# A change to a kernel

A Trainium2 kernel in raw Bass. Each change is traced through the code before it is run; then its result is given, and at the end why.

## The inputs

From the reference program:

~~~python
D_MODEL = 1024
BATCH = 1
SEQ = 512
DEPTH = 1
GDN_HEADS = 8
GDN_DK = 128
GDN_DV = 128
SSD_HEADS = 16
SSD_HEADDIM = 64
SSD_GROUPS = 2
SSD_STATE = 128
CONV_K = 4
CHUNK = 64
D_FF = 2816
FFN_CONV_K = 3
EPS = 1e-6
GDN_QK = GDN_HEADS * GDN_DK
GDN_V = GDN_HEADS * GDN_DV
SSD_D = SSD_HEADS * SSD_HEADDIM
SSD_BC = SSD_GROUPS * SSD_STATE
SSD_HPG = SSD_HEADS // SSD_GROUPS
MIX_WIDTH = GDN_V + SSD_D
GDN_CONV_CH = 2 * GDN_QK + GDN_V
SSD_CONV_CH = SSD_D + 2 * SSD_BC
IN_SPLITS = (GDN_QK, GDN_QK, GDN_V, GDN_V, GDN_HEADS, GDN_HEADS,
             SSD_D, SSD_D, SSD_BC, SSD_BC, SSD_HEADS)
D_IN_PROJ = sum(IN_SPLITS)
DEPTH_2 = 2
Q_BLOCK = 128
NORM_EPS = 1e-6
SB_HEADS = 8
SB_HEAD_DIM = 64
SB_WIDTH = SB_HEADS * SB_HEAD_DIM
POOL_WINDOWS = (2, 4, 8, 16)
POOL_GROUPS = len(POOL_WINDOWS)
POOL_WIDTH = D_MODEL - SB_WIDTH
POOL_GROUP_DIM = POOL_WIDTH // POOL_GROUPS
EVEN_IN_WIDTH = 3 * SB_WIDTH + POOL_WIDTH
EVEN_MIX_WIDTH = SB_WIDTH + POOL_WIDTH
GLA_HEADS = 4
def setup_inputs(seed=0):
    out = dict(first_inputs(seed))
    for name, value in second_inputs(seed + 1).items():
        if name != "x":
            out[name + "_2"] = value
    return out
def setup_inputs(seed=0):
    import zlib
    import numpy as np
    out = dict(_drawn_inputs(seed))
    spreads = {}
    factors = {'ffn_conv_b': 2.775,
     'mix_norm_even_2': 5.283,
     'sb_q_gain_2': 8.0,
     'sb_k_gain_2': 8.0,
     'mix_norm_odd_2': 4.386,
     'gla_b_a_2': 26.933,
     'gla_o_gain_2': 23.639,
     'ffn_norm_2': 4.37,
     'ffn_conv_b_2': 8.0}
    for name, (base, spread) in spreads.items():
        noise = np.random.default_rng([zlib.crc32(name.encode()), seed]).standard_normal(out[name].shape)
        drawn = base * np.exp(spread * noise) if base else spread * noise
        out[name] = __import__('jax').numpy.asarray(drawn.astype(out[name].dtype))
    for name, factor in factors.items():
        out[name] = (out[name] * factor).astype(out[name].dtype)
    return out
~~~

## The kernel

This version passes the check below. Parts that the changes do not touch are left out, as marked.

~~~python
from contextlib import ExitStack
import numpy as np
import concourse.bass as bass
from concourse import mybir
F32 = mybir.dt.float32
F32R = mybir.dt.float32r
ALU = mybir.AluOpType
ACT = mybir.ActivationFunctionType
P = 128
S = 512
D = 1024
KD = D // P
# ... lines 13 to 37 left out
def program(nc, x_in, w8, w11, par_in, cst_in, small_in, out, plan):
    cols = columns()
    ctx = ExitStack()
    with ctx:
# ... lines 42 to 65 left out
        ident, ones, upper, lower, halves = (cst[:, k * P:(k + 1) * P] for k in range(5))
# ... lines 67 to 87 left out
        for at0 in (0, 8, 16):
            first_weights[at0] = [tuple(place(f"first_{n}{at0}_{j}", KD * P, FREE + (at0 + 4 * j + 2 * m) * TILE, F32R)
                                        for m, n in enumerate(("hi", "lo"))) for j in range(2)]
        acc = [ctx.enter_context(nc.psum_tensor(f"acc{j}", [P, S], F32)) for j in range(2)]
        bank = [ctx.enter_context(nc.psum_tensor(f"bank{j}", [P, S], F32)) for j in range(2, 8)]
        ss = bank[0]
        sems = {}
        def sem(name):
            if name not in sems:
                sems[name] = ctx.enter_context(nc.semaphore(name))
            return sems[name]
        params_in, small_loaded, x_loaded = sem("params_in"), sem("small_loaded"), [sem(f"x_loaded{j}") for j in range(KD // 2)]
        raw_in = [sem(f"raw_in{j}") for j in range(RAW)]
        w_hi_ready, w_lo_ready = sem("w_hi_ready"), sem("w_lo_ready")
        unit_done = sem("unit_done")
        acc_read = sem("acc_read")
        sq_ready, sq_summed, rms_ready = sem("sq_ready"), sem("sq_summed"), sem("rms_ready")
        sq_added = sem("sq_added")
        hn_ready, hh_ready, h_ready = sem("hn_ready"), sem("hh_ready"), sem("h_ready")
        tap_ready, conv_step = sem("tap_ready"), sem("conv_step")
        silu_ready, prod_ready, fh_ready, f_ready = (sem(n) for n in ("silu_ready", "prod_ready", "fh_ready", "f_ready"))
        scaled = sem("scaled")
        x_ready = sem("x_ready")
        ln_ready = sem("ln_ready")
        out_stored = sem("out_stored")
        constants_ready = sem("constants_ready")
        NORM_COLUMNS, ALL_PARAMS = 9, 16 * 9
        assert cols.start["eps"] == 0 and cols.start["g_pre_mix"] == 1
        def log_exp(act):
            nc.scalar.preload_act_table_set("natural_log_exp_and_others")
        def load_units(sp, src, n0, u0, count):
            kt = src.shape[2] // P
            def group(n0, u0, size, i):
                for j in range(size):
                    u, unit = u0 + j, n0 + j if i is None else i * RAW + (n0 + j)
                    if u >= RAW:
                        sp.wait_ge(w_lo_ready, at(u - RAW + 1, i, RAW))
                    sp.dma_start(raw[u % RAW][:, 0:kt * P],
                                 src[bass.ds(unit, 1), :, :].rearrange("a p c -> p (a c)")
                                 ).then_inc(raw_in[u % RAW], 16)
            head = count % RAW + (RAW if u0 == 0 else 0)
            group(n0, u0, head, None)
            with sp.Fori(0, (count - head) // RAW) as i:
                group(n0 + head, u0 + head, RAW, i)
        def split_hi(act, u, i, per, kt, first=None, behind=SPLIT):
            hi = whi[u % SPLIT] if first is None else first[0]
            act.wait_ge(raw_in[u % RAW], at(16 * (u // RAW + 1), i, 16 * per // RAW))
            if u >= behind and first is None:
                act.wait_ge(unit_done, at(u - behind + 1, i, per))
            nc.scalar.activation(hi[:, 0:kt * P], raw[u % RAW][:, 0:kt * P], ACT.Copy).then_inc(w_hi_ready, 1)
        def split_lo(dve, u, i, per, kt, first=None, behind=SPLIT):
            hi, lo = (whi[u % SPLIT], wlo[u % SPLIT]) if first is None else first
            dve.wait_ge(w_hi_ready, at(u + 1, i, per))
            nc.vector.tensor_tensor(lo[:, 0:kt * P], raw[u % RAW][:, 0:kt * P],
                                    hi[:, 0:kt * P].bitcast(F32), ALU.subtract).then_inc(w_lo_ready, 1)
        def last_splits(split, eng, u, j, kt, nxt):
            if nxt is None:
                split(eng, u, None, 0, kt)
            elif j == 2:
                for m in range(2):
                    split(eng, u + m, None, 0, kt, nxt[m])
            else:
                split(eng, u + 1, None, 0, kt, None, 2 * SPLIT)
        def next_splits(split, eng, c):
            split(eng, c["u"] + 3, None, 0, KD, None, 2 * SPLIT)
            if c["fan"] == 3:
                split(eng, c["u"] + 4, None, 0, KD)
        def accum(c, j):
            spare = c["spare"]
            return spare[j] if j < len(spare) else acc[(c["t"] + j) % 2]
# ... lines 158 to 163 stand in the diff
            pe.wait_ge(w_lo_ready, u0 + n)
            for k in range(KD):
                pe.wait_ge(ready[0], ready[1] + k + 1)
                for j in range(n):
                    a, (wh, wl) = c["spare"][j], (x[:, k * P:(k + 1) * P] for x in w[j])
                    nc.tensor.matmul(a[:, :], wh, tile(hi, k), start=k == 0, stop=False)
                    nc.tensor.matmul(a[:, :], wh, tile(lo, k), start=False, stop=False)
                    last = nc.tensor.matmul(a[:, :], wl, tile(hi, k), start=False, stop=k == KD - 1)
                    if k == KD - 1:
                        last.then_inc(unit_done, 1)
                if after and k in after:
                    after[k]()
        def multiply(pe, u, t, i, per, per_t, kt, hi, lo, start=True, stop=True, ready=None, part=None, c=None):
            w, a, m = u % SPLIT, acc[t % 2], None
            if c and u - c["u"] < len(c["spare"]) + 2:
                m = u - c["u"]
                a = accum(c, m)
            if not part:
                pe.wait_ge(w_lo_ready, at(u + 1, i, per))
                if m is not None:
                    pe.wait_ge(acc_read, c["t"])
                elif start and t >= 2:
                    pe.wait_ge(acc_read, at(t - 1, i, per_t))
            for k in range(kt) if part is None else range(kt * part // 4, kt * (part + 1) // 4):
                if ready:
                    pe.wait_ge(ready[0], ready[1] + k + 1)
                wh, wl = whi[w][:, k * P:(k + 1) * P], wlo[w][:, k * P:(k + 1) * P]
                nc.tensor.matmul(a[:, :], wh, tile(hi, k), start=start and k == 0, stop=False)
                nc.tensor.matmul(a[:, :], wh, tile(lo, k), start=False, stop=False)
                last = nc.tensor.matmul(a[:, :], wl, tile(hi, k), start=False, stop=stop and k == kt - 1)
            if part in (None, 3):
                last.then_inc(unit_done, 1)
        def rms_act(act, summed, r, width):
            act.wait_ge(sq_summed, summed)
            nc.scalar.activation(ln[:, :], ss[:, :], ACT.Ln, scale=1.0 / width, bias=col("eps")).then_inc(ln_ready, 1)
            act.wait_ge(ln_ready, r + 1)
            nc.scalar.activation(rs[:, :], ln[:, :], ACT.Exp, scale=-0.5).then_inc(rms_ready, 1)
        def norm_pe(pe, c):
            pe.wait_ge(params_in, 32)
            pe.wait_ge(sq_added, c["add"] + KD - 1)
            nc.tensor.matmul(ss[:, :], ones, hn[0][:, :], start=True, stop=True).then_inc(sq_summed, 1)
        NARROW = 32
        early = [tuple(place(f"early_{n}{j}", KD * P, FREE + (24 + 4 * j + 2 * m) * TILE, F32R)
                       for m, n in enumerate(("hi", "lo"))) for j in range(2)]
        tab_w = place("tab_w", KD * NARROW, FREE + 17 * TILE)
        normed_x = place("normed_x", KD * S, FREE + 40 * TILE)
        fold = place("fold", NARROW, FREE + 16 * TILE)
        def norm_act(act, c, made):
            for k in range(KD):
                act.wait_ge(*made(k))
                square(act, c, tile(X, k), k, sq, hn[0])
            split_hi(act, 0, None, 0, KD, early[0])
            act.wait_ge(params_in, 32)
            rms_act(act, c["ssum"] + 1, c["rms"], D)
            split_hi(act, 1, None, 0, KD, early[1])
            for k in range(KD):
                act.wait_ge(hn_ready, c["hn"] + k + 1)
                nc.scalar.activation(tile(HH, k), tile(normed_x, k), ACT.Copy).then_inc(hh_ready, 1)
            split_hi(act, 2, None, 0, KD, None, 2 * SPLIT)
        def norm_dve(dve, c, gain):
            for k in range(1, KD):
                dve.wait_ge(sq_ready, c["sq"] + k + 1)
                if k > 1:
                    dve.wait_ge(sq_added, c["add"] + k - 1)
                nc.vector.tensor_tensor(hn[0][:, :], hn[0][:, :], sq[k % 2][:, :], ALU.add).then_inc(sq_added, 1)
            split_lo(dve, 0, None, 0, KD, early[0])
# ... lines 230 to 264 left out
        def squares_pe(pe, c, total):
            pe.wait_ge(sq_added, c["add"] + KD - 2)
            nc.tensor.matmul(ss[:, :], ones, total[:, :], start=True, stop=False).then_inc(sq_summed, 1)
        def last_square_pe(pe, c, buffers):
            pe.wait_ge(sq_ready, c["sq"] + KD)
            nc.tensor.matmul(ss[:, :], ones, buffers[(KD - 1) % 2][:, :], start=False, stop=True).then_inc(sq_summed, 1)
# ... lines 271 to 286 left out
        def later_pe(pe, c, k0=POOLED, k1=KD):
            for k in range(k0, k1):
                pe.wait_ge(sq_ready, c["sq"] + k + 1)
                nc.tensor.matmul(ss[:, :], ones, tile(squares, k), start=k == POOLED, stop=False).then_inc(sq_summed, 1)
# ... lines 291 to 293 left out
            nc.tensor.matmul(ss[:, :], ones, tile(squares, 0), start=False, stop=True).then_inc(sq_summed, 1)
        def scale(dve, c, j, i=None, per=0, u=None):
# ... lines 296 to 298 left out
            a = accum(c, j)
# ... lines 300 to 324 left out
        def up_act(act, c):
            u0, t0, p0 = c["u"], c["t"], c["pair"]
            def body(g, i):
                def n(base, per):
                    return at(base + per * g, i, per)
                for j in range(4):
                    u, p = u0 + 4 * g + j, p0 + 2 * g + j // 2
                    act.wait_ge(unit_done, n(u0 + j + 1, 4))
                    if g or j == 3:
                        split_hi(act, u + 2, i, 4, HALF if g == KF // 2 - 1 and j >= 2 else KD)
                    act.wait_ge(scaled, n(c["scaled"] + j + 1, 4))
                    if p >= 2:
                        act.wait_ge(f_ready, n(p0 + j // 2 - 1, 2))
                    k = n((c["ffn"] * 2 * KF + j) * 4, 16)
                    w = (lambda m: col("ffn", k + m)) if i is None else (lambda m: dcol("ffn", k + m))
                    a = accum(c, 4 * g + j)
                    nc.scalar.activation(taps[j][:, :], a[:, :], ACT.Identity, scale=w(2), bias=w(3)).then_inc(tap_ready, 1)
                    if g == 0 and j == 1 and c["fan"] == 2:
                        split_hi(act, u0 + 4, None, 0, KD)
                    if j % 2:
                        act.wait_ge(acc_read, n(t0 + j, 4))
                        nc.scalar.activation(taps[j - 1][:, :], taps[j - 1][:, :], ACT.Silu).then_inc(silu_ready, 1)
                        act.wait_ge(prod_ready, n(p0 + j // 2 + 1, 2))
                        pair = n(j // 2, 2)
                        o = tile(FH, pair) if i is None else dtile(FH, pair)
                        nc.scalar.activation(o, taps[j - 1][:, :], ACT.Copy).then_inc(fh_ready, 1)
            groups(act, KF // 2, body, 2)
        def up_dve(dve, c):
            u0, t0 = c["u"], c["t"]
            def body(g, i):
                def n(base, per):
                    return at(base + per * g, i, per)
                for j in range(4):
                    scale(dve, c, 4 * g + j, i, 4)
                    if g or j == 3 or (j == 2 and c["fan"] == 2):
                        split_lo(dve, u0 + 4 * g + j + 2, i, 4, HALF if g == KF // 2 - 1 and j >= 2 else KD)
                    a = accum(c, 4 * g + j)
                    k = n((c["ffn"] * 2 * KF + j) * 4, 16)
                    w = (lambda m: col("ffn", k + m)) if i is None else (lambda m: dcol("ffn", k + m))
                    dve.wait_ge(tap_ready, n(c["tap"] + j + 1, 4))
                    nc.vector.scalar_tensor_tensor(out=taps[j][:, 1:S], in0=a[:, 0:S - 1], scalar=w(1),
                                                   in1=taps[j][:, 1:S], op0=ALU.mult,
                                                   op1=ALU.add).then_inc(conv_step, 1)
                    dve.wait_ge(conv_step, n(c["conv"] + j + 1, 4))
                    nc.vector.scalar_tensor_tensor(out=taps[j][:, 2:S], in0=a[:, 0:S - 2], scalar=w(0),
                                                   in1=taps[j][:, 2:S], op0=ALU.mult,
                                                   op1=ALU.add).then_inc(acc_read, 1)
            groups(dve, KF // 2, body, 2)
        def up_pool(pool, c):
            t0, p0 = c["t"], c["pair"]
            def body(g, i):
                def n(base, per):
                    return at(base + per * g, i, per)
                for b in range(2):
                    pool.wait_ge(silu_ready, n(p0 + b + 1, 2))
                    pool.wait_ge(acc_read, n(t0 + 2 * b + 2, 4))
                    nc.gpsimd.tensor_tensor(taps[2 * b][:, :], taps[2 * b][:, :], taps[2 * b + 1][:, :],
                                            ALU.mult).then_inc(prod_ready, 1)
                    pool.wait_ge(fh_ready, n(p0 + b + 1, 2))
                    pair = n(b, 2)
                    o, h = (tile(FL, pair), tile(FH, pair)) if i is None else (dtile(FL, pair), dtile(FH, pair))
                    nc.gpsimd.tensor_tensor(o, taps[2 * b][:, :], h.bitcast(F32), ALU.subtract).then_inc(f_ready, 1)
            groups(pool, KF // 2, body, 2)
        def up_pe(pe, c):
            u0, t0 = c["u"], c["t"]
            def body(g, i):
                if g == 0:
                    first_units(pe, c)
# ... lines 393 to 398 stand in the diff
            if c["norm"]["ahead"]:
                fan(pe, c, HH, HL, (h_ready, c["h"] - KD), {KD - 2: lambda: squares_pe(pe, c["norm"], hn[0])})
                last_square_pe(pe, c["norm"], sq)
                return
            pe.wait_ge(w_lo_ready, c["u"] + 1)
            busy(c["spare"][0], c["first"][0][0], 18)
            fan(pe, c, HH, HL, (h_ready, c["h"] - KD), {KD - 2: lambda: later_pe(pe, c["norm"], POOLED, KD - 1)})
            later_pe(pe, c["norm"], KD - 1)
        def back_pe(pe, c, kt, units, hi, lo, ready, square=False, first=None, begun=0):
            u0, t0 = c["u"], c["t"]
            per = 4 // units
            def body(g, i):
                for j in range(4):
                    h = j % units
                    multiply(pe, u0 + 4 * g + j, t0 + per * g + j // units, i, 4, per, kt,
                             hi[h] if isinstance(hi, tuple) else hi[:, h * kt * S:(h + 1) * kt * S],
                             lo[h] if isinstance(lo, tuple) else lo[:, h * kt * S:(h + 1) * kt * S],
                             start=h == 0, stop=h == units - 1,
                             ready=(ready[0], ready[1] + h * kt) if g == 0 and j < max(units, begun) else None,
                             part=3 if g == 0 and j < begun else None)
                    if first and g == 0 and j == 0:
                        first()
                    if square and g == 2 * units - 1 and j == 2:
                        squares_pe(pe, c, hn[0])
            groups(pe, 2 * units, body)
            if square:
                last_square_pe(pe, c, sq)
        def back_act(act, c, kt, units, kt_next, y=None, ahead=None):
            log_exp(act)
            def body(g, i):
                for j in range(4):
                    act.wait_ge(unit_done, at(c["u"] + 4 * g + j + 1, i, 4))
                    k = 4 * g // units + j // units
                    if y and j % 2:
                        square(act, c, acc[(c["t"] + k) % 2][:, :], k, sq, hn[0])
                    u, last = c["u"] + 4 * g + j + 2, g == 2 * units - 1 and j >= 2
                    if last and ahead and j == 3:
                        continue
                    if last and kt_next:
                        last_splits(split_hi, act, u, j, kt_next, c["next_first"])
                    elif not last:
                        split_hi(act, u, i, 4, kt)
                    if ahead and (j + 1) % units == 0:
                        ahead_act(act, *ahead, k)
            groups(act, 2 * units, body, 2 * units - 1 if y or ahead else 1)
        def back_dve(dve, c, kt, units, kt_next, dst=None, ahead=None):
            per = 4 // units
            def body(g, i):
                for j in range(4):
                    if (j + 1) % units == 0:
                        t, k = c["t"] + per * g + j // units, at(per * g + j // units, i, per)
                        x, y = (tile if i is None else dtile)(X, k), dst and (tile if i is None else dtile)(dst, k)
                        dve.wait_ge(unit_done, at(c["u"] + 4 * g + j + 1, i, 4))
                        if dst:
                            dve.wait_ge(sq_ready, at(c["sq"] + per * g + j // units + 1, i, per))
                            nc.vector.tensor_copy(y, acc[t % 2][:, :]).then_inc(acc_read, 1)
                        else:
                            nc.vector.tensor_tensor(x, x, acc[t % 2][:, :], ALU.add).then_inc(acc_read, 1)
                    u, last = c["u"] + 4 * g + j + 2, g == 2 * units - 1 and j >= 2
                    if last and ahead and j == 3:
                        continue
                    if last and kt_next:
                        last_splits(split_lo, dve, u, j, kt_next, c["next_first"])
                    elif not last:
                        split_lo(dve, u, i, 4, kt)
                    if ahead and (j + 1) % units == 0:
                        later_low(dve, *ahead, 4 * g // units + j // units)
# ... lines 466 to 489 left out
        def gla_act(act, c):
            u0, t0 = c["u"], c["t"]
            def read(j, out, func=ACT.Copy, scale=1.0, rows=P):
# ... lines 493 to 496 left out
                nc.scalar.activation(out, accum(c, j)[0:rows, :], func, scale=scale).then_inc(acc_read, 1)
# ... lines 498 to 551 left out
            nc.scalar.activation(tile(gla_r, KD - 1), accum(c, R0 + KD - 1)[:, :], ACT.Silu).then_inc(acc_read, 1)
# ... lines 553 to 562 left out
        def gla_dve(dve, c):
            u0, t0 = c["u"], c["t"]
# ... lines 565 to 568 left out
            def kdec(h):
                dve.wait_ge(g_exp, 2 * h + 1)
                dve.wait_ge(acc_read, t0 + K0 + h + 1)
# ... lines 572 to 619 left out
            def gate(k):
                dve.wait_ge(g_sq, k + 1)
                dve.wait_ge(acc_read, t0 + R0 + k + 1)
# ... lines 623 to 658 left out
        def gla_pool(pool, c):
            pool.wait_ge(acc_read, c["t"] + 1)
# ... lines 661 to 667 left out
        def gla_pe(pe, c):
            u0, t0 = c["u"], c["t"]
            def mult(j):
                multiply(pe, u0 + j, t0 + j, None, 0, 0, KD, HH, HL, c=c)
# ... lines 672 to 680 left out
            def gate(h):
                pe.wait_ge(acc_read, t0 + 1)
# ... lines 683 to 691 left out
            def turn_v(j):
                pe.wait_ge(acc_read, t0 + V0 + j + 1)
# ... lines 694 to 723 left out
            def head_sums(h):
                for k in range(2 * h, 2 * h + 2):
                    pe.wait_ge(g_sq, k + 1)
                    nc.tensor.matmul(bank[h][:, :], ones, gla_sq[k][:, :], start=k % 2 == 0, stop=k % 2 == 1).then_inc(g_sum, 1)
            for j in range(2 * GH):
                if j == 2 * GH - 2:
                    head_sums(0)
                    head_sums(1)
                    for part in range(4):
                        multiply(pe, u0 + R0 + j, t0 + R0 + j, None, 0, 0, KD, HH, HL, c=c, part=part)
# ... lines 734 to 794 left out
        def sb_act(act, c):
            u0, t0 = c["u"], c["t"]
            def read(j, out, turned=0):
# ... lines 798 to 803 left out
                nc.scalar.activation(out, accum(c, j)[:, :], ACT.Copy).then_inc(acc_read, 1)
# ... lines 805 to 807 left out
            def read_qk(m):
# ... lines 809 to 813 left out
                act.wait_ge(acc_read, t0 + 8 + m + 1)
# ... lines 815 to 866 left out
        def sb_dve(dve, c):
            u0, t0 = c["u"], c["t"]
# ... lines 869 to 960 left out
        def sb_pool(pool, c):
            step = 0
            for g in range(4):
                src, win = tile(sb_xb, g), tile(sb_win, g % 2)
                pool.wait_ge(acc_read, c["t"] + 4 + g + 1)
# ... lines 966 to 989 left out
        def sb_pe(pe, c):
            u0, t0 = c["u"], c["t"]
            def mult(j):
                multiply(pe, u0 + j, t0 + j, None, 0, 0, KD, HH, HL, c=c)
# ... lines 994 to 1049 left out
            def turn_v(j):
                pe.wait_ge(acc_read, t0 + j + 1)
# ... lines 1052 to 1111 left out
        NC, NH = S // P, 8
# ... lines 1113 to 1137 left out
        conv_out = scratch1("conv_out", 4)
        l_tab, l_arg, l_soft = (place("l_" + n, S, FREE + k * TILE) for k, n in enumerate(("tab", "arg", "soft")))
        def chunk(t, k):
            return t[:, k * P:(k + 1) * P]
        def by_chunk(t):
            return t[:, :].rearrange("p (c n) -> p c n", c=NC)
        def half_blocks(t, l, odd):
            return t.rearrange("p (m two b) -> p m two b", two=2, b=1 << l)[:, :, odd, :]
        def each_chunk(m):
            return m.unsqueeze(1).to_broadcast([P, NC, P])
        def head_of(table, cols_, base, h):
            v = table[:, base:base + NC * cols_].rearrange("p (c n) -> p c n", c=NC)
            return v[:, :, h:h + 1].to_broadcast([P, NC, P])
        def head_col(table, k, h):
            return table[:, k + h:k + h + 1]
        a_steps, a_pe, a_dve = sem("tables_act"), sem("tables_pe"), sem("tables_dve")
        def tables_in_act(act, c):
            act.wait_ge(a_pe, 1)
            nc.scalar.activation(l_tab[:, :], bank[5][:, :], ACT.Copy).then_inc(acc_read, 1)
        def tables_act(act):
            nc.scalar.activation(t_neg[:, :], col("rows", 24, 24), ACT.Exp).then_inc(a_steps, 1)
            act.wait_ge(a_dve, 2)
            nc.scalar.activation(l_soft[:, 0:128], l_arg[:, 0:128], ACT.Abs).then_inc(a_steps, 1)
            act.wait_ge(a_steps, 2)
            nc.scalar.activation(l_soft[:, 0:128], l_soft[:, 0:128], ACT.Exp, scale=-1.0).then_inc(a_steps, 1)
            act.wait_ge(a_steps, 3)
            nc.scalar.activation(l_soft[:, 0:128], l_soft[:, 0:128], ACT.Ln, bias=1.0).then_inc(a_steps, 1)
        def beta_act(act):
            act.wait_ge(a_dve, 3)
            beta = t_beta[:, :].rearrange("p (c n) -> p c n", c=NC)
            nc.scalar.activation(beta, by_chunk(t_soft)[:, :, 0:8], ACT.Exp, scale=-1.0).then_inc(a_steps, 1)
        def sums_exp_act(act):
            act.wait_ge(a_pe, 3)
            nc.scalar.activation(t_rows[0:96, :], bank[2][0:96, 0:P], ACT.Copy).then_inc(a_steps, 1)
            act.wait_ge(a_pe, 6)
            nc.scalar.activation(t_exp[:, :], bank[1][:, 0:288], ACT.Exp).then_inc(a_steps, 1)
            sums = bank[1][:, 0:96].rearrange("p (c n) -> p c n", c=NC)[:, :, 0:8]
            for table, sign in ((t_sum, 1.0), (t_negsum, -1.0)):
                nc.scalar.activation(table[:, :].rearrange("p (c n) -> p c n", c=NC), sums, ACT.Copy,
                                     scale=sign).then_inc(a_steps, 1)
            nc.scalar.activation(t_cum[:, :], bank[1][:, 0:96], ACT.Copy).then_inc(a_steps, 1)
        def tables_dve(dve):
            dve.wait_ge(a_pe, 2)
            arg, ps = l_arg[:, 0:128].rearrange("p (c n) -> p c n", c=NC), bank[0][:, 0:128].rearrange("p (c n) -> p c n", c=NC)
            nc.vector.tensor_scalar(arg[:, :, 0:8], ps[:, :, 0:8], -1.0, None, ALU.mult).then_inc(a_dve, 1)
            nc.vector.tensor_tensor(arg[:, :, 8:32], ps[:, :, 8:32],
                                    col("rows", 0, 24).unsqueeze(1).to_broadcast([P, NC, 24]), ALU.add).then_inc(a_dve, 1)
        def softplus_dve(dve):
            dve.wait_ge(a_steps, 4)
            dve.wait_ge(a_dve, 2)
            nc.vector.scalar_tensor_tensor(out=t_soft[:, :], in0=l_arg[:, 0:128], scalar=0.0, in1=l_soft[:, 0:128],
                                           op0=ALU.max, op1=ALU.add).then_inc(a_dve, 1)
            dve.wait_ge(a_dve, 3)
            nc.vector.scalar_tensor_tensor(out=t_ld[:, :].rearrange("p (c n) -> p c n", c=NC),
                                           in0=by_chunk(t_soft)[:, :, 8:32], scalar=-1.0,
                                           in1=t_neg[:, :].unsqueeze(1).to_broadcast([P, NC, 24]),
                                           op0=ALU.mult, op1=ALU.mult).then_inc(a_dve, 1)
        def beta_exp_dve(dve):
            dve.wait_ge(a_steps, 7)
            eg = t_exp[:, 0:96].rearrange("p (c n) -> p c n", c=NC)[:, :, 0:8]
            nc.vector.scalar_tensor_tensor(out=t_nbe[:, :].rearrange("p (c n) -> p c n", c=NC), in0=eg, scalar=-1.0,
                                           in1=t_beta[:, :].rearrange("p (c n) -> p c n", c=NC),
                                           op0=ALU.mult, op1=ALU.mult).then_inc(a_dve, 1)
        def tables_pe(pe, c):
            pe.wait_ge(acc_read, c["t"] + 1)
            for k in range(NC):
# ... lines 1204 to 1209 stand in the diff
                    pe.wait_ge(params_in, ALL_PARAMS)
                    for j in range(KD):
                        g = j % 4
                        last = nc.tensor.matmul(bank[5][NARROW * g:NARROW * (g + 1), :], tab_w[:, NARROW * j:NARROW * (j + 1)],
                                                tile(normed_x, j), start=j < 4, stop=j >= 4, skip_group_check=True)
                    last.then_inc(a_pe, 1)
                for m in range(2):
                    a, (wh, wl) = bank[3 + m], (x[:, k * P:(k + 1) * P] for x in early[m])
                    if k == 0:
                        pe.wait_ge(w_lo_ready, m + 1)
                    nc.tensor.matmul(a[:, :], wh, tile(HH, k), start=k == 0, stop=False)
                    nc.tensor.matmul(a[:, :], wh, tile(HL, k), start=False, stop=False)
                    last = nc.tensor.matmul(a[:, :], wl, tile(HH, k), start=False, stop=k == KD - 1)
                    if k == KD - 1:
                        last.then_inc(unit_done, 1)
        def chunk_sums_pe(pe):
            pe.wait_ge(a_dve, 4)
            nc.tensor.matmul(bank[2][0:96, 0:P], t_ld[:, :], upper, start=True, stop=True).then_inc(a_pe, 1)
            for k, m in enumerate((upper, ones, lower)):
                nc.tensor.matmul(bank[1][:, 96 * k:96 * k + 96], m, t_ld[:, :], start=True, stop=True).then_inc(a_pe, 1)
        def at_tile(name, k, n=1):
            return place(name, n * S, FREE + k * TILE)
        c_tap, c_step, c_silu = sem("l_tap_ready"), sem("l_conv_step"), sem("l_silu_ready")
        def conv_acc(c, cv):
            return bank[2 + cv.unit] if cv.unit in (1, 2) else acc[(c["t"] + cv.unit) % 2]
        def tap_act(act, c, cv):
            nc.scalar.activation(cv.out, conv_acc(c, cv)[:, :], ACT.Identity, scale=par[:, cv.col + 3:cv.col + 4],
                                 bias=par[:, cv.col + 4:cv.col + 5]).then_inc(c_tap, 1)
        def tap_dve(dve, c, cv, b):
            a, o = conv_acc(c, cv), cv.out
            if b == 1:
                dve.wait_ge(c_tap, cv.m + 1)
            else:
                dve.wait_ge(c_step, 2 * cv.m + b - 1)
            nc.vector.scalar_tensor_tensor(out=o[:, b:S], in0=a[:, 0:S - b], scalar=par[:, cv.col + 3 - b:cv.col + 4 - b],
                                           in1=o[:, b:S], op0=ALU.mult, op1=ALU.add
                                           ).then_inc(acc_read if b == 3 else c_step, 1)
        class Conv:
            def __init__(self, out, unit, col0, m):
                self.out, self.unit, self.col, self.m = out, unit, col0, m
        AM, QK, QD, KN = (at_tile("l_" + n, 8 + 8 * k, 8) for k, n in enumerate(("am", "qk", "qd", "kn")))
        conv_q, conv_k = [at_tile(f"l_q{j}", 40 + j) for j in range(2)], [at_tile(f"l_k{j}", 42 + j) for j in range(2)]
        l_sq, l_rs = [at_tile(f"l_sq{j}", 44 + j) for j in range(2)], [at_tile(f"l_rs{j}", 46 + j) for j in range(2)]
        l_qn, l_gb, l_e, l_eu, l_eg = (at_tile("l_" + n, 3 + k) for k, n in enumerate(("qn", "gb", "e", "eu", "eg")))
        l_blk, l_tmp, l_inv = at_tile("l_blk", 0, 2), at_tile("l_tmp", 2), small
        conv_v, l_z = at_tile("l_v", 40), [at_tile(f"l_z{j}", 42 + 2 * j) for j in range(2)]
        l_xt = [at_tile(f"l_xt{j}", k) for j, k in enumerate((45, 41, 43))]
        l_x, l_m, l_yt, l_small, l_t, l_vb, l_kd = (at_tile("l_" + n, k) for n, k in (
            ("x", 46), ("m", 47), ("yt", 5), ("small", 6), ("t", 7), ("vb", 3), ("kd", 4)))
        l_ors = place("l_ors", S, tab0 + 512 * 4)
        l_r, l_state = l_small[:, 0:P], l_small[:, 3 * P:4 * P]
        l_vn = [l_small[:, P:2 * P], l_small[:, 2 * P:3 * P]]
        PLANE = P * P + P
        a_dram = nc.dram_tensor("a_dram", [NH, NC * PLANE], F32, kind="Internal")
        x_dram, xt_dram = (nc.dram_tensor(n, [NH, NC * PLANE], F32, kind="Internal") for n in ("x_dram", "xt_dram"))
        def dram_head(t, h):
            return bass.AP(t, h * NC * PLANE, [[P, P], [PLANE, NC], [1, P]])
        def dram_blocks(t, h):
            return bass.AP(t, h * NC * PLANE, [[PLANE // 4, 16], [P, 32], [1, 32]])
        BATCHES = ((0, 1, 2), (3, 4, 5), (6, 7))
        BATCH_AT = (0, 64, 0)
        def batch_rows(batch):
            return slice(BATCH_AT[batch], BATCH_AT[batch] + 16 * len(BATCHES[batch]))
        def heads_until(batch):
            return BATCHES[batch][-1] + 1
        def q_conv(h):
# ... lines 1276 to 1300 left out
        def prep_act(act, c):
            u0, t0 = c["u"], c["t"]
# ... lines 1303 to 1315 left out
            for h in range(1, NH + 1):
# ... lines 1317 to 1325 left out
                for k, (conv, n) in enumerate(((conv_q, 1), (conv_k, 2))):
                    act.wait_ge(acc_read, t0 + 2 * p + n + 1)
# ... lines 1328 to 1397 left out
                nc.vector.tensor_tensor(x[:, j + 1:32, 0:j + 1], x[:, j + 1:32, 0:j + 1], t, ALU.subtract).then_inc(c_inv, 1)
            if j1 == 31 and batch:
                dve.wait_ge(c_inv, base + 62)
                nc.vector.tensor_copy(a, x.rearrange("p i j -> p j i")).then_inc(c_inv, 1)
        INVERSE_A = {(4, 1): (0, 0, 4), (5, 0): (0, 4, 8), (5, 1): (0, 8, 11), (6, 0): (0, 11, 14), (6, 1): (0, 14, 17),
                     (7, 0): (0, 17, 20), (7, 1): (0, 20, 25), (8, 0): (0, 25, 31), (8, 1): (1, 0, 2)}
        def prep_dve(dve, c):
            u0 = c["u"]
            tables_dve(dve)
            split_lo(dve, u0 + 4, None, 0, KD)
            for b in (1, 2, 3):
                tap_dve(dve, c, q_conv(0), b)
            softplus_dve(dve)
            for h in range(1, NH + 1):
                p = h - 1
                for b in (1, 2, 3):
                    tap_dve(dve, c, k_conv(p), b)
                if h > 1:
                    split_lo(dve, u0 + 2 + 2 * h, None, 0, KD)
                if p == 0:
                    beta_exp_dve(dve)
                else:
                    decayed_dve(dve, p - 1)
                if (h, 0) in INVERSE_A:
                    inverse_dve(dve, *INVERSE_A[h, 0])
                for b in (1, 2, 3):
                    tap_dve(dve, c, q_conv(h) if h < NH else v_conv(0), b)
                split_lo(dve, u0 + 3 + 2 * h, None, 0, KD)
                dve.wait_ge(s_rs, 2 * p + 1)
                nc.vector.tensor_tensor(tile(KN, p), conv_k[p % 2][:, :], l_rs[1][:, :], ALU.mult).then_inc(c_n, 1)
                dve.wait_ge(s_rs, 2 * p + 2)
                if p:
                    dve.wait_ge(p_prod, 2 * (p - 1) + SCORES)
                    dve.wait_ge(g_qd, p)
                nc.vector.scalar_tensor_tensor(out=l_qn[:, :], in0=conv_q[p % 2][:, :], scalar=P ** -0.5, in1=l_rs[0][:, :],
                                               op0=ALU.mult, op1=ALU.mult).then_inc(c_n, 1)
                if (h, 1) in INVERSE_A:
                    inverse_dve(dve, *INVERSE_A[h, 1])
        def prep_pool(pool, c):
            nc.gpsimd.memset(l_inv[:, :], 0.0).then_inc(g_zero, 1)
            pool.wait_ge(g_zero, 1)
            pool.wait_ge(z_filled, 32 * NH)
            nc.gpsimd.memset(l_inv[:, 0:1024:33], 1.0).then_inc(g_zero, 1)
        def four(out, lhs, rhs):
            for k in range(NC):
                last = nc.tensor.matmul(chunk(out, k), chunk(lhs, k), rhs if rhs is upper else chunk(rhs, k), start=True, stop=True)
            return last
        def products(pe, p):
            pe.wait_ge(c_n, 2 * p + 1)
            if p:
                pe.wait_ge(c_qk, p)
            four(bank[3], tile(KN, p), tile(KN, p)).then_inc(p_prod, 1)
            pe.wait_ge(c_n, 2 * p + 2)
            four(bank[4], tile(KN, p), l_qn).then_inc(p_prod, 1)
        def prep_pe(pe, c):
            def unit(n, part=None):
                multiply(pe, c["u"] + n, n % 2 if n in (3, 4) else c["t"] + n, None, 0, 0, KD, HH, HL, part=part)
            begin_pe(pe, c)
            tables_pe(pe, c)
            for h in range(1, NH + 1):
                p = h - 1
                unit(1 + 2 * h)
                if p == 0:
                    chunk_sums_pe(pe)
                    unit(2 + 2 * h)
                    pe.wait_ge(a_steps, 10)
                for k in range(2):
# ... lines 1465 to 1470 stand in the diff
        def yt_act(act, h, l):
            n = 2 * h + l - 4
            act.wait_ge(p_yt, n)
            if n > 1:
                act.wait_ge(p_xyt, n - 1)
            else:
                act.wait_ge(c_a, NH)
                act.wait_ge(g_eu, NH)
            nc.scalar.activation(l_yt[:, :], bank[4][:, :], ACT.Copy).then_inc(s_yt, 1)
        def z_act(act, c, h):
            act.wait_ge(unit_done, c["u"] + 18 + 2 * h + 1)
            if h >= 2:
                act.wait_ge(g_o, h - 1)
            elif h == 0:
                act.wait_ge(c_n, 2 * NH - 2)
            else:
                act.wait_ge(p_sum, 2 * NH)
            nc.scalar.activation(l_z[h % 2][:, :], acc[(c["t"] + 18 + 2 * h) % 2][:, :], ACT.Silu).then_inc(acc_read, 1)
        def v_act(act, c, h):
            act.wait_ge(acc_read, c["t"] + 17 + 2 * h + 1)
            nc.scalar.activation(conv_v[:, :], conv_v[:, :], ACT.Silu).then_inc(s_v, 1)
        def s_act(act, c, j):
            act.wait_ge(acc_read, c["t"] + 33 + j + 1)
            nc.scalar.activation(tile(conv_out, j), tile(conv_out, j), ACT.Silu).then_inc(c_silu, 1)
        def o_rms_act(act, h):
            act.wait_ge(p_osum, h + 1)
            nc.scalar.activation(l_ors[:, :], bank[3][:, :], ACT.Ln, scale=1.0 / P, bias=col("eps")).then_inc(s_oln, 1)
            act.wait_ge(s_oln, h + 1)
            nc.scalar.activation(l_ors[:, :], l_ors[:, :], ACT.Exp, scale=-0.5).then_inc(s_ors, 1)
        def heads_act(act, c):
            u0 = c["u"]
            def vn(h, k):
                act.wait_ge(p_vn, 4 * h + k + 1)
                if h == 0 and k == 0:
                    act.wait_ge(c_qk, NH)
                nc.scalar.activation(l_vn[k % 2], bank[0][:, P:2 * P], ACT.Copy).then_inc(s_vn, 1)
            v_act(act, c, 0)
            z_act(act, c, 0)
            split_hi(act, u0 + 20, None, 0, KD)
            yt_act(act, 0, 5)
            yt_act(act, 0, 6)
            for h in range(NH):
                act.wait_ge(unit_done, u0 + 19 + 2 * h + 1)
                if h < NH - 1:
                    act.wait_ge(p_vt, h + 1)
                    tap_act(act, c, v_conv(h + 1))
                else:
                    act.wait_ge(x_spread, 32 * NH)
                    tap_act(act, c, s_conv(0))
                split_hi(act, u0 + 21 + 2 * h, None, 0, KD)
                vn(h, 0)
                if h:
                    o_rms_act(act, h - 1)
                if h < NH - 1:
                    yt_act(act, h + 1, 5)
                vn(h, 1)
                if h < NH - 1:
                    v_act(act, c, h + 1)
                vn(h, 2)
                if h < NH - 1:
                    z_act(act, c, h + 1)
                else:
                    act.wait_ge(unit_done, u0 + 35)
                    tap_act(act, c, s_conv(1))
                split_hi(act, u0 + 22 + 2 * h, None, 0, KD)
                if h < NH - 1:
# ... lines 1537 to 1657 left out
        def heads_pool(pool, c):
# ... lines 1659 to 1666 left out
            def out(h):
                pool.wait_ge(c_t, h + 1)
                pool.wait_ge(acc_read, c["t"] + 18 + 2 * h + 1)
# ... lines 1670 to 1685 left out
        def heads_pe(pe, c):
# ... lines 1687 to 1765 left out
            for h in range(NH):
# ... lines 1767 to 1799 left out
                nc.tensor.matmul(bank[3][:, :], ones, l_t[:, :], start=True, stop=True).then_inc(p_osum, 1)
# ... lines 1801 to 1942 left out
        def rest_dve(dve, c, k):
# ... lines 1944 to 1947 left out
            if REST[k][1]:
                w = cols.start["ssd_conv"] + 5 * REST[k][1]
                dve.wait_ge(c_tap, m + 1)
                for b in (1, 2, 3):
                    if b > 1:
                        dve.wait_ge(c_step, 2 * m + b - 1)
                    nc.vector.scalar_tensor_tensor(out=o[:, b:S], in0=a[:, 0:S - b], scalar=par[:, w + 3 - b:w + 4 - b],
                                                   in1=o[:, b:S], op0=ALU.mult, op1=ALU.add
                                                   ).then_inc(acc_read if b == 3 else c_step, 1)
            else:
                dve.wait_ge(unit_done, u + 1)
                nc.vector.tensor_copy(o[:, :], a[:, :]).then_inc(acc_read, 1)
            if k in TAPS_FIRST:
                split_lo(dve, u + 2, None, 0, KD)
        def rest_silu(act, c, k, done=None):
            act.wait_ge(acc_read, c["t"] + 37 + k + 1)
            o = REST[k][0]
            nc.scalar.activation(o[:, :], o[:, :], ACT.Silu).then_inc(done or c_silu, 1)
        def rest_pe(pe, c, k, part=None):
            u, t, _ = unit_counts(c, k)
# ... lines 1968 to 2152 left out
        def ssd_sums(pe, g):
            for k in range(4):
                pe.wait_ge(d_sq, 4 * g + k + 1)
                nc.tensor.matmul(bank[3][:, :], ones, sd_sq[k][:, :], start=k == 0, stop=k == 3).then_inc(d_sum, 1)
# ... lines 2157 to 2247 left out
        def mix_dve(dve, c):
            for m, (k, h) in enumerate(MIX):
                u = c["u"] + m
                if h:
                    dve.wait_ge(unit_done, u + 1)
                    dve.wait_ge(sq_ready, c["sq"] + k + 1)
                    nc.vector.tensor_copy(tile(Y1, k), mix_acc(c, k)[:, :]).then_inc(acc_read, 1)
# ... lines 2255 to 2260 left out
        def mix_pe(pe, c):
            for m, (k, h) in enumerate(MIX):
                u, w, a = c["u"] + m, (c["u"] + m) % SPLIT, mix_acc(c, k)
                pe.wait_ge(w_lo_ready, u + 1)
                if h == 0 and k not in (2, 3):
                    pe.wait_ge(acc_read, c["t"] + k - 1)
# ... lines 2267 to 2314 left out
        for at_, (kind, arg) in enumerate(plan):
            c = dict(n)
            if kind in SPARE:
                at0 = 8 * FIRST[plan[at_ - 2]]
                c["fan"] = 3 if plan[at_ - 1][0] == "post" else 2
# ... lines 2320 to 2364 left out
            elif kind == "project":
# ... lines 2366 to 2369 left out
                made = lambda k, t0=c["t"]: (acc_read, t0 + k + 1)
            elif kind == "down":
# ... lines 2372 to 2374 left out
                made = lambda k, t0=c["t"]: (acc_read, t0 + k + 1)
        block = ctx.enter_context(nc.Block())
        @block.sync
        def _(sp):
# ... lines 2379 to 2384 left out
            for kind, arg, c, _ in stages:
# ... lines 2386 to 2406 left out
        def _(act):
# ... lines 2408 to 2430 left out
        def _(dve):
# ... lines 2432 to 2455 left out
        def _(pool):
# ... lines 2457 to 2474 left out
        def _(pe):
# ... lines 2476 to 2501 left out
def constants():
    r = np.arange(P)
    p, f = r[:, None], r[None, :]
    parts = [p == f, np.ones((P, P)), p <= f, p > f, p // 64 == f // 64]
    for b in (1, 2, 4, 8, 16, 32, 64):
        parts.append((p // (2 * b) == f // (2 * b)) & (p // b % 2 == 1) & (f // b % 2 == 0))
    parts += [np.where(p >= f, -1.0, 0.0), -np.ones((P, P)), np.where(p >= f, -1e30, 0.0)]
# ... lines 2509 to 2575 left out
~~~

## The check

Each version is built for the chip and then run in the instruction-level simulator with its race detector on. The run must end, and the outputs must be finite and agree with the reference within bounds. A version can fail by a data race, a semaphore race, a deadlock, NaN or inf, wrong values, a read of memory that it has not written, or a refusal by the build. The simulator fills memory that was never written with NaN and refuses most reads of bytes that still belong to an earlier tile.

## Change 1, to the kernel above

~~~diff
--- before.py
+++ after.py
@@ -158,6 +158,9 @@
         def busy(out, w, n):
             for _ in range(n):
                 nc.tensor.matmul(out[:, :], w[:, 0:P], w[:, 0:S], start=True, stop=True)
+        def keep_warm(out, n):
+            for _ in range(n):
+                nc.tensor.matmul(out[:, 0:P], ones, ones, start=True, stop=True)
         def fan(pe, c, hi, lo, ready, after=None):
             u0, n = c["u"], c["fan"]
             w = [c["first"][j] if j < 2 else (whi[(u0 + j) % SPLIT], wlo[(u0 + j) % SPLIT]) for j in range(n)]
@@ -393,6 +396,9 @@
                 for j in range(4):
                     m = 4 * g + j
                     if m >= c["fan"]:
+                        if c["fan"] == 3 and m == 5:
+                            pe.wait_ge(acc_read, t0)
+                            keep_warm(accum(c, m), 13)
                         multiply(pe, u0 + m, t0 + m, i, 4, 4, KD, HH, HL, c=None if i is not None else c)
             groups(pe, KF // 2, body, 2)
         def first_units(pe, c):
@@ -1204,6 +1210,7 @@
                 last = nc.tensor.matmul(bank[0][:, 32 * k:32 * k + 32], chunk(l_tab, k), fold[:, :], start=True, stop=True)
             last.then_inc(a_pe, 1)
         def begin_pe(pe, c):
+            keep_warm(bank[0], 8)
             for k in range(KD):
                 pe.wait_ge(h_ready, c["h"] - KD + k + 1)
                 if k == KD - 1:
@@ -1465,6 +1472,8 @@
                     pe.wait_ge(s_sq, 2 * p + k + 1)
                     nc.tensor.matmul(bank[k][:, :], ones, l_sq[k][:, :], start=True, stop=True).then_inc(p_sum, 1)
                 if p:
+                    if h == NH:
+                        keep_warm(bank[2], 8)
                     unit(2 + 2 * h)
                 if h < NH:
                     products(pe, p)
~~~

### Trace

1. The hunks, in order.
- Hunk 1 adds `keep_warm(out, n)`: n matmuls writing `out[:, 0:P]` (PSUM, 128 × 128 fp32), both operands `ones` = `cst[:, 128:256]` in SBUF, no wait and no increment.
- Hunk 2, `up_pe`: for `fan == 3` and `m == 5` (g = 1, j = 1), a wait on `acc_read` at `t0`, then 13 writes into `accum(c, 5)`.
- Hunk 3, `begin_pe`: 8 writes into `bank[0]` (= `ss`) before the k loop, reading `ones`.
- Hunk 4, `prep_pe`: at h = 8 (p = 7), 8 writes into `bank[2]` before `unit(18)`.

2. Legality. `ones` is already the stationary operand in `norm_pe`, and `chunk_sums_pe` passes `upper`, a slice of the same `cst` with the same dtype, as moving operand. The output is 128 fp32 columns, 512 bytes of a 2 KiB bank. No memory and no semaphore count is added, so every existing wait value keeps its meaning.

3. Hunk 2, which buffer? `accum(c, 5)` is `spare[5]` if `len(spare) > 5`, else `acc[(t0 + 5) % 2]`. The following `multiply` uses `accum(c, m)` when `u - c["u"] < len(c["spare"]) + 2` and c is passed, and then waits `pe.wait_ge(acc_read, c["t"])`. That is the same value, `t0`, that the new line waits for. `groups(pe, KF // 2, body, 2)` appears to run g = 0, 1 with `i` None; its body is left out.

4. Hunk 2, is an earlier result still being read there? If `len(spare)` ≥ 4, unit 5 is the first user of its buffer in this stage: with 4 spares units 0 to 3 use spares, unit 4 and unit 5 take the two `acc` tensors. Then the dummy writes stand under the same guard as the real `start=True` write into the whole bank. If `len(spare)` were 3, unit 3 would sit in `acc[(t0 + 3) % 2]`, the same parity as 5; `multiply` would wait for `acc_read` ≥ t0 + 4 and the new wait at `t0` would fall short. The length of `spare` is set in lines left out, so this stays open. With 4 or more, the real group's `start=start and k == 0` overwrites all 512 columns afterwards; the Trainium skill (PSUM — Partial Sum Buffer) states that matmuls start and complete in program order.

5. Hunk 3, who writes `ones` before this read? `cst` is filled from `cst_in`, and the printed guard for the existing use is `pe.wait_ge(params_in, 32)` in `norm_pe`, directly before its matmul with `ones`. `begin_pe` has no such wait at its head: its first wait is `h_ready` inside the loop, after the new line. The answer therefore depends on whether `norm_pe` runs before `begin_pe` on TensorE.

6. The data flow fixes that order. `begin_pe` waits for `h_ready` ≥ `c["h"] - KD + 1`, the low halves of the normed input. `norm_act` calls `rms_act`, which waits for `sq_summed`, and `norm_pe` increments that on TensorE. The normed tiles need `rs` from `rms_act`. With `norm_pe` after `begin_pe` the passing kernel would deadlock, so `norm_pe` comes first and its `params_in` wait closes the read of `ones`.

7. Hunk 3, who else touches `bank[0]` at that point? `ss = bank[0]`. `norm_pe` ends with `nc.tensor.matmul(ss[:, :], ones, hn[0][:, :], start=True, stop=True).then_inc(sq_summed, 1)`. ScalarE then does `act.wait_ge(sq_summed, summed)` and `nc.scalar.activation(ln[:, :], ss[:, :], ACT.Ln, ...)`, reading all 512 columns. The new matmuls write columns 0 to 127 of the same bank, all 128 partitions.

8. Is that write ordered after the Ln read? The read signals `ln_ready`, then the Exp signals `rms_ready`. In the old code TensorE's next write to `bank[0]` is in `tables_pe`, behind the `h_ready` waits, which follow from the rms result. The new writes come before `pe.wait_ge(h_ready, ...)` for k = 0. No printed TensorE function waits on `ln_ready` or `rms_ready`. The TensorE dispatch block is left out; in the printed lines nothing lies between `norm_pe`'s matmul and the 8 writes. They overlap the Ln read with no order. The Trainium skill (PSUM — Partial Sum Buffer) states that two engines on one bank and quadrant at once collide. The values suffer as well: each entry becomes 128 in place of the sum of squares for tokens 0 to 127.

9. Hunk 4. `bank[2]` was read by `tap_act` and `tap_dve` only for `cv.unit` 1, 2 as `bank[3]`, `bank[4]`, so not there; `sums_exp_act` reads `bank[2][0:96, 0:P]` as `a_steps` increment 6, and `pe.wait_ge(a_steps, 10)` at p = 0 covers it. Any per-head use of `bank[2]` in preparation lies in lines left out.

10. Weighing. Hunk 2 and hunk 4 rest partly on unseen lines and come later in the program. Hunk 3 comes first, and the unordered write against ScalarE's read of `ss` holds on every schedule. The race detector should report it before wrong values reach an output.

Verdict before the run: it fails with a data race (chance of passing: 12 in 100).

### Result

The version failed with a data race.

~~~text
PsumBankConflict: PSUM bank conflict (core 0): Activation READ(bank2) and the earlier PE WRITE(bank2) both use PSUM bank 2, partitions 0-31, and nothing orders them: the earlier instruction is PE instruction #9 and engine Activation is only synchronized with PE instructions through #1.
Prior Instruction I-7565 :  PE Matmult out=[dt.float32@bank2_set:[[512, 128], [1, 128]]] in=[dt.float32@cst_62_set+128:[[1920, 128], [1, 128]], dt.float32@cst_62_set+128:[[1920, 128], [1, 128]]] start_tensor_calc=True stop_tensor_calc=True tile_size=(128, 128) tile_position=(0, 0) 
Current Instruction I-1034 : ACT Activation wait:S[sq_summed]>=1 out=[dt.float32@ln_68_set:[[512, 128], [1, 512]]] in=[dt.float32@bank2_set:[[512, 128], [1, 512]], dt.float32@par_61_set:[[914, 128], [1, 1]], 0.0009765625, 0] func=ActivationFunctionType.Ln  update:S[ln_ready]++1
~~~

## Trying a fix

Step 8 found it: PE instruction #9 is the last of `begin_pe`'s eight dummy writes, #1 is `norm_pe`'s matmul, and `bank2` is `bank[0]`, read by the Ln. `bank[3]`, opened next by TensorE with `start=k == 0`, needs no wait on ScalarE.

~~~diff
--- before.py
+++ after.py
@@ -1211,5 +1211,5 @@
             last.then_inc(a_pe, 1)
         def begin_pe(pe, c):
-            keep_warm(bank[0], 8)
+            keep_warm(bank[3], 8)
             for k in range(KD):
                 pe.wait_ge(h_ready, c["h"] - KD + k + 1)
~~~

The Ln keeps `bank[0]` to itself. No printed line reads `bank[3]` before `begin_pe` fills it, and its first real matmul overwrites all 512 columns in TensorE order. No count or space changes. Hunk 4 looks covered by the `a_steps` wait for 10. The main risk is hunk 2: its wait at `t0` is enough only with four or more spares, which is likely but set in left-out lines. Chance of passing: 84 in 100.

The patched version passed the check.

The run confirms that pointing the eight writes at `bank[3]` cures the fault, and that nothing it hid fails the check; the patched version was not run on a chip. No wait is added and all three warm-up bursts stay, so nothing of the change is given up. That `t0` suffices in hunk 2 still rests on left-out lines. Hunks 2 and 4 were not tested alone.

## Why change 1 failed

The rule is in the message and in the Trainium skill (PSUM — Partial Sum Buffer): two engines must not use one bank and quadrant unordered. Before the change, TensorE's later writes to `bank[0]` stood behind the `h_ready` waits. A chip can be harmed (not run): a collision error or a wrong read where they overlap, and 128 in place of the sums for tokens 0 to 127 where the writes land first.

The trace in hindsight. Steps 7 and 8 decided it, and they hold. Step 8 rested on the left-out TensorE dispatch block, and the message settles that point. Step 3 guessed at `groups`, and step 4 left `len(spare)` open; no run shows either. Step 9 left per-head uses of `bank[2]` open, though `prep_pe` is printed whole and writes that bank in `chunk_sums_pe` and the new line alone; only uses by other engines can lie in left-out lines. The patched version keeps `keep_warm(accum(c, m), 13)`, `keep_warm(bank[2], 8)` and the read of `ones` from steps 5 and 6, and the check found no race in them.

To carry over. When dummy warm-up matmuls are added to a raw Bass kernel, resolve the target through its aliases (`ss = bank[0]`) and check that every other engine's read or write of that PSUM bank in the same quadrants is ordered against the new writes; a wait that stands after the new writes does not order them behind an access that is still pending.
